# A change to a kernel

A Trainium2 kernel in raw Bass. Each change is traced through the code before it is run; then its result is given, and at the end why.

## The inputs

From the reference program:

~~~python
D_MODEL = 1024
BATCH = 1
SEQ = 256
DEPTH = 2
CHUNK = 64
N_EVEN = (DEPTH + 1) // 2
N_ODD = DEPTH // 2
EPS = 1e-6
NEG_INF = -1e30
HEAD_DIM = 64
A_HEADS = 8
A_KV_HEADS = 2
A_GROUP = A_HEADS // A_KV_HEADS
A_WINDOW = 128
A_WIN_CHUNKS = A_WINDOW // CHUNK
B_HEADS = 8
B_LEFT_CHUNKS = 8
B_MAX_REL = 256
A_Q_W = A_HEADS * HEAD_DIM
A_KV_W = A_KV_HEADS * HEAD_DIM
B_W = B_HEADS * HEAD_DIM
IN_W = A_Q_W + 2 * A_KV_W + 3 * B_W
IN_SPLITS = [A_Q_W, A_Q_W + A_KV_W, A_Q_W + 2 * A_KV_W, A_Q_W + 2 * A_KV_W + B_W, A_Q_W + 2 * A_KV_W + 2 * B_W]
MIX_W = A_Q_W + B_W
C_HEADS = 16
C_Q_LORA = 384
C_KV_LORA = 256
C_NOPE = 64
C_ROPE = 32
C_QK = C_NOPE + C_ROPE
C_V = 64
ROPE_THETA = 10000.0
Q_BLOCK = 128
D_FF = 2816
N_EXPERTS = 8
TOP_K = 2
EXPERT_FF = 3584
kernel_name = "hybrid_chunk_causal_swa_u2_mla_moe"
~~~

The reference program's inputs, by name, type and shape:

~~~text
x: float32 [1, 256, 1024]
ev_attn_norm: float32 [1, 1024]
ev_w_in: float32 [1, 1024, 2304]
ev_a_q_norm: float32 [1, 64]
ev_a_k_norm: float32 [1, 64]
ev_a_sinks: float32 [1, 8]
ev_b_q_norm: float32 [1, 64]
ev_b_k_norm: float32 [1, 64]
ev_b_rel_bias: float32 [1, 8, 513]
ev_w_out: float32 [1, 1024, 1024]
ev_ffn_norm: float32 [1, 1024]
ev_w_gate: float32 [1, 1024, 2816]
ev_w_up: float32 [1, 1024, 2816]
ev_w_down: float32 [1, 2816, 1024]
od_attn_norm: float32 [1, 1024]
od_w_dq: float32 [1, 1024, 384]
od_q_a_norm: float32 [1, 384]
od_w_uq: float32 [1, 384, 1536]
od_w_dkv: float32 [1, 1024, 288]
od_kv_a_norm: float32 [1, 256]
od_w_ukv: float32 [1, 256, 2048]
od_q_norm: float32 [1, 96]
od_k_norm: float32 [1, 96]
od_w_o: float32 [1, 1024, 1024]
od_ffn_norm: float32 [1, 1024]
od_router: float32 [1, 1024, 8]
od_e_gate: float32 [1, 8, 1024, 3584]
od_e_up: float32 [1, 8, 1024, 3584]
od_e_down: float32 [1, 8, 3584, 1024]
~~~

## The kernel

This version passes the check below. Parts that the changes do not touch are left out, as marked.

~~~python
from contextlib import ExitStack
import numpy as np
import concourse.bass as bass
from concourse import mybir
ALU = mybir.AluOpType
ACT = mybir.ActivationFunctionType
AX = mybir.AxisListType
F32 = mybir.dt.float32
F32R = mybir.dt.float32r
I32 = mybir.dt.int32
U32 = mybir.dt.uint32
P = 128
D = 1024
KD = D // P
SEQ = 256
TB = SEQ // P
# ... lines 17 to 21 left out
A_HEADS, A_KV, B_HEADS = 8, 2, 8
# ... lines 23 to 28 left out
N_EXP = 8
# ... lines 30 to 36 left out
NW = 512
RING = 7
PIECE = KD * NW
SPLITS = 4
QUARTER = PIECE // 4
LEAD = SPLITS
E_PLACES = 7 * (0, 1, 2, 3, 4) + (0, 1, 2, 3) + 9 * (0, 1, 2, 3, 4)
AHEAD = 4
HEADS0 = A_HEADS + B_HEADS
# ... lines 46 to 49 left out
E_PIECE = RING * PIECE // E_RING
# ... lines 51 to 73 left out
O_ORDER = ((0, 0), (0, 2), (0, 4), (1, 0), (0, 6), (1, 2), (1, 4), (1, 6))
O_AFTER = 2
O_TILES = {9: (0,), 12: (1,), 15: (2,), 16: (3,), 17: (4,), 18: (5,), 19: (6,), 20: (7,)}
# ... lines 77 to 79 left out
C_ID, C_TRI, C_IOTA, C_DIST, C_MASK, C_ROT = 0, 128, 256, 384, 768, 1152
C_TOK = C_ROT + TB * 2 * C_ROPE
C_ALL = C_TOK + TB
G_FWD = {0: 0, 1: KD, 2: 2 * KD, 3: 3 * KD}
# ... lines 84 to 86 left out
G_AK, G_BQ, G_BK, G_CQ, G_CK = (G_AQ + i for i in range(1, 6))
G_ALL = G_CK + 1
# ... lines 89 to 105 left out
    for b, at, keys in ((0, 0, P), (1, P, 2 * P)):
# ... lines 107 to 120 left out
def plan(w):
    pieces, quarters = [], []
    def add(stage, src, nk, n, place, kind="", c=0):
# ... lines 124 to 127 left out
        pieces.append(dict(stage=stage, src=src, nk=nk, n=n, place=place, kind=kind, c=c, per=per,
                           q0=first, q1=len(quarters)))
    def cols(ap, c0, n):
# ... lines 131 to 149 left out
    for j, (stage, src, nk, n) in enumerate(small):
# ... lines 151 to 154 left out
        at = [first + i for i, (c, _) in enumerate(O_ORDER) if c == j]
        pieces.append(dict(stage="o", src=cols(w["w_o"], j * NW, NW), nk=KD, n=NW, place=3 + j, kind="", c=j, per=2,
                           q0=at[0], q1=at[-1] + 1))
# ... lines 158 to 189 left out
def trunk(nc, a, out):
# ... lines 191 to 194 left out
    pieces, quarters = plan(weights)
# ... lines 196 to 203 left out
    with ExitStack() as ctx:
        def sb(name, shape, dt=F32):
            return ctx.enter_context(nc.sbuf_tensor(name, shape, dt))
        def sem(name):
            return ctx.enter_context(nc.semaphore(name))
        ring = sb("ring", [P, RING, PIECE])
        beside = sb("beside", [P, E_PIECE])
        w_hi = sb("w_hi", [P, SPLITS, QUARTER], F32R)
        w_lo = sb("w_lo", [P, SPLITS, QUARTER], F32R)
        flat = sb("flat", [P, 2 * TB * D])
        xres = flat[:, 0:TB * D].rearrange("p (t d) -> p t d", t=TB)
        h = sb("h", [P, TB, D])
        hT_hi = sb("hT_hi", [P, KD, SEQ], F32R)
        hT_lo = sb("hT_lo", [P, KD, SEQ], F32R)
        aT_hi = sb("aT_hi", [P, 5, SEQ], F32R)
        aT_lo = sb("aT_lo", [P, 5, SEQ], F32R)
# ... lines 220 to 224 left out
        g_cols = sb("g_cols", [P, G_ALL])
# ... lines 226 to 239 left out
        ident = cst[:, C_ID:C_ID + P]
        NORM = 66
# ... lines 242 to 249 left out
        acf = act_t[:, :, :].rearrange("p t n -> p (t n)")
# ... lines 251 to 277 left out
        bank = [ctx.enter_context(nc.psum_tensor(f"bank{i}", [P, NW], F32)) for i in range(8)]
# ... lines 279 to 284 left out
        lo_ready = sem("lo_ready")
        quarter_used = sem("quarter_used")
# ... lines 287 to 300 left out
        h_ready = sem("h_ready")
        first_hot = sem("first_hot")
        weighed = sem("weighed")
        hT_turned = sem("hT_turned")
        hT_hi_ready = sem("hT_hi_ready")
        hT_lo_ready = sem("hT_lo_ready")
        copied_act = sem("copied_act")
        copied_dve = sem("copied_dve")
        x_added = sem("x_added")
# ... lines 310 to 328 left out
        first_half = sem("first_half")
# ... lines 330 to 336 left out
        o_lo = sem("o_lo")
# ... lines 338 to 422 left out
        def o_bank(j, t):
            return bank[4 - 4 * j + t]
        first_o = pieces[stage_pieces("o")[0]]["q0"]
# ... lines 426 to 440 left out
        e_hi_at = [w_hi[:, p, :].rearrange("p (a n) -> p a n", a=8) for p in range(SPLITS)]
        e_hi_at += [hT_hi[:, :, CAP:2 * CAP]]
        e_lo_at = [w_lo[:, p, :].rearrange("p (a n) -> p a n", a=8) for p in range(SPLITS)]
        e_lo_at += [hT_lo[:, :, CAP:2 * CAP]]
        eT_hi = aT_hi[:, :, :].rearrange("p a n -> p (a n)")
        eT_lo = aT_lo[:, :, :].rearrange("p a n -> p (a n)")
# ... lines 447 to 456 left out
        spread = ones[:, :].rearrange("p (t j e) -> p t j e", t=TB, j=N_EXP)
        h_rows = nc.dram_tensor("h_rows", (SEQ, D), F32, kind="Internal").ap()
# ... lines 459 to 467 stand in the diff
        route_ready = sem("route_ready")
        gain_row_loaded = sem("gain_row_loaded")
# ... lines 470 to 478 left out
        e_once = sem("e_once")
# ... lines 480 to 502 left out
        X_ADDS = {0: 0, 1: 4, 2: 8, 3: 12}
# ... lines 504 to 524 left out
        def _(sp):
            def load_rows(which):
# ... lines 527 to 531 left out
                else:
                    sp.dma_start(sinks[:, :], a["ev_a_sinks"].to_broadcast([P, A_HEADS])).then_inc(rows_loaded, 16)
                    sp.dma_start(gq[:, :], a["od_q_norm"].to_broadcast([P, C_QK])).then_inc(rows_loaded, 16)
                    sp.dma_start(gk[:, :], a["od_k_norm"].to_broadcast([P, C_QK])).then_inc(rows_loaded, 16)
            sp.dma_start(cst[:, 0:C_TRI], const[:, 0:C_TRI]).then_inc(consts_loaded, 16)
            for half in range(2):
                cols = slice(half * NW, (half + 1) * NW)
# ... lines 539 to 543 left out
            for n, p in enumerate(pieces):
# ... lines 545 to 557 left out
                if before:
                    sp.wait_ge(lo_ready, pieces[before[-1]]["q1"])
                if p["stage"] == "ffn" and p["place"] >= 5 and all(pieces[m]["stage"] != "ffn" for m in before):
                    sp.wait_ge(pv_done, HEADS0)
# ... lines 562 to 573 left out
            for i in range(E_PIECES):
                if i < E_RING:
                    under = {i * E_PIECE // PIECE, ((i + 1) * E_PIECE - 1) // PIECE}
                    sp.wait_ge(lo_ready, max(p["q1"] for p in pieces if p["place"] in under))
                    if 5 in under or 6 in under:
                        sp.wait_ge(pv_done, HEADS)
                else:
                    sp.wait_ge(lo_ready, split_of_piece(i - E_RING))
                load(0, i, e_ring(i), e_arrived[i % E_RING])
                if i == E_RING - 1:
                    sp.wait_ge(x_added, X_ADDS[3])
                    sp.dma_start(out[0].rearrange("(t p) d -> p t d", p=P), xres[:, :, :]).then_inc(x_stored, 16)
            def load_narrow(s):
                e = sp.value_load(ids[0:1, bass.ds(upto(s, 2, 1), 1)], min_val=0, max_val=N_EXP - 1)
                for i in range(E_PIECES):
# ... lines 589 to 591 left out
                    if i < E_RING:
                        sp.wait_ge(lo_ready, upto(s, EQ, split_of_piece(E_PIECES - E_RING + i)))
                    elif is_beside(s, i - E_RING):
                        sp.wait_ge(lo_ready, split_of_piece(E_PIECES - E_RING))
# ... lines 596 to 598 left out
            def load_wide(s):
                e = sp.value_load(ids[0:1, bass.ds(upto(s, 2, 2), 1)], min_val=0, max_val=N_EXP - 1)
                for i in range(E_PIECES):
                    if i < E_RING:
                        sp.wait_ge(n_used, upto(s, E_PIECES, E_PIECES - E_RING + i + 1))
                    else:
                        sp.wait_ge(lo_ready, upto(s, EQ, EQ + split_of_piece(i - E_RING)))
# ... lines 606 to 615 left out
                load_wide((u, PLAIN))
            load_narrow((last, 0))
            sp.wait_ge(x_stored, 16)
# ... lines 619 to 653 stand in the diff
            tri = cst[:, C_TRI:C_TRI + P]
            pe.matmul(bank[5][:, 0:8], tri, mask(0), start=True, stop=True)
            pe.matmul(bank[5][:, 8:16], ones[:, :], mask(0), start=True, stop=False)
# ... lines 657 to 663 stand in the diff
                for k in range(KD):
                    for t in range(TB):
                        mm = pe.matmul(bank[1 + k // 4 * 2][:, (k % 4) * P:(k % 4 + 1) * P],
# ... lines 667 to 673 left out
            def turn_rows():
                for k in range(KD):
                    mm = pe.transpose(bank[1 + k // 4 * 2][:, (k % 4) * P:(k % 4 + 1) * P],
                                      he[:, k * P:(k + 1) * P], ident)
# ... lines 678 to 681 left out
            def quarter(s, n):
                pe.wait_ge(lo_ready, upto(s, EQ, NQ + n + 1))
# ... lines 684 to 692 left out
                mm.then_inc(quarter_used, 1)
# ... lines 694 to 801 left out
        def _(pe):
            normed = {stage_pieces(s)[0]: n for n, s in enumerate(("in", "ffn", "dq"))}
            def three(dst, hi, lo, whi, wlo, first, final):
                pe.matmul(dst, hi, whi, start=first, stop=False)
                pe.matmul(dst, lo, whi, start=False, stop=False)
                return pe.matmul(dst, hi, wlo, start=False, stop=final)
            def product(q, dst, s_hi, s_lo, ks=None):
                n, k0, kn = quarters[q]
                p = pieces[n]
                pe.wait_ge(lo_ready, q + 1)
                if n in normed:
                    pe.wait_ge(hT_lo_ready, KD * normed[n] + k0 + kn)
                for k in ks or range(k0, k0 + kn):
                    for o in range(0, p["n"], NW):
# ... lines 816 to 821 left out
                        if q in ROW_ENDS and o == 0 and k + 1 == k0 + kn:
                            mm.then_inc(first_half, 1)
                if ks is None or k0 + kn - 1 in ks:
                    mm.then_inc(quarter_used, 1)
                return mm
            def flags(p, k):
                if p["kind"] == "rows":
                    return k == 0 and p["c"] == 0, k == p["nk"] - 1 and p["c"] == 1
                if p["kind"] != "down":
                    return k == 0, k == p["nk"] - 1
                lastc = max(x["c"] for x in pieces if x["kind"] == "down")
                return k == 0 and p["c"] == 0, k == p["nk"] - 1 and p["c"] == lastc
# ... lines 834 to 837 left out
            def turn_norm(n, banks=range(4)):
                for b in banks:
                    if n == 0:
                        pe.wait_ge(x_loaded[b // 2], 16)
                    else:
                        pe.wait_ge(x_added, X_ADDS[n] - 2 * TB + TB * (b // 2 + 1))
                    for kk in range(2):
                        for t in range(TB):
                            k = 2 * b + kk
                            at = kk * SEQ + t * P
                            mm = pe.transpose(norm_bank(n, b)[:, at:at + P], xres[:, t, k * P:(k + 1) * P], ident)
                    mm.then_inc(hT_turned, 1)
            def turn_latents(ks, src, of):
                pe.wait_ge(copied_act, of["na"])
                pe.wait_ge(copied_dve, of["nd"])
                for k in ks:
                    for t in range(TB):
                        mm = pe.transpose(lat_at(k)[:, t * P:(t + 1) * P],
                                          src[:, t, (k - ks[0]) * P:(k - ks[0] + 1) * P], ident)
                mm.then_inc(lat_turned, 1)
            def o_tile(n):
                j, k0 = O_ORDER[n // 2]
                k = k0 + n % 2
                if k == 0:
                    pe.wait_ge(copied_act, lin[stage_lin("ukv")[-1][0]]["na"])
# ... lines 863 to 868 stand in the diff
                        prev = lin[i - 2]
                        pe.wait_ge(copied_act, prev["na"])
                        pe.wait_ge(copied_dve, prev["nd"])
                    p = pieces[c["piece"]]
                    for q in range(p["q0"], p["q1"]):
# ... lines 874 to 876 left out
                        if stage == "uq" and c["j"] == 0 and q == p["q1"] - 1:
                            turn_latents(range(3, 5), lkv, lin[i - 1])
            def keys_values(first, last):
                projection("ukv", lambda k, t: aT_hi[:, 3 + k, t * P:(t + 1) * P],
                           lambda k, t: aT_lo[:, 3 + k, t * P:(t + 1) * P], first, last)
            def in_quarter(q):
                i = quarters[q][0]
                if i >= 2 and quarters[q][1] == 0:
# ... lines 885 to 887 left out
            def out_quarter(q):
                n, k0, _ = quarters[q]
# ... lines 890 to 893 left out
                pe.wait_ge(o_lo, max(ORDER0.index(2 * k), ORDER0.index(2 * k + 1)) + 1)
# ... lines 895 to 897 left out
            def heads0():
# ... lines 899 to 910 left out
                for i in range(STEPS0):
# ... lines 912 to 928 left out
                    if 0 <= n < HEADS0 and n % 2:
                        pe.wait_ge(pT_ready, n + 1)
                        if n >= 3:
                            pe.wait_ge(o_lo, n - 1)
# ... lines 933 to 960 left out
            def attention(g0, g1):
                for i in range(g0, g1 + 5):
                    if i < g1:
                        qs, ks, _, w = sources(i)
                        if i >= HEADS0:
                            pe.wait_ge(k_ready, i - HEADS0 + 1)
# ... lines 967 to 995 left out
                    if g0 <= j < g1 and j % 2:
                        pe.wait_ge(pT_ready, j + 1)
                        if j >= 3:
                            pe.wait_ge(o_lo, j - 1)
# ... lines 1000 to 1041 left out
            def idle_matmuls(n):
                for _ in range(n):
                    pe.matmul(bank[6][:, 0:P], ones[:, :], ones[:, :], start=True, stop=True)
# ... lines 1045 to 1048 left out
            pe.transpose(bank[7][:, 0:G_ALL], g_rows, ident[0:G_ALL, 0:G_ALL]).then_inc(gains_turned, 1)
            idle_matmuls(3)
            turn_norm(0, (0, 1))
            idle_matmuls(6)
# ... lines 1053 to 1060 left out
            projection("dq", sT(hT_hi), sT(hT_lo))
            projection("dkv", sT(hT_hi), sT(hT_lo))
            pe.wait_ge(lat_lo, 3)
            projection("uq", sT(aT_hi), sT(aT_lo))
            pe.wait_ge(lat_lo, 5)
# ... lines 1066 to 1082 stand in the diff
                for t in range(TB):
# ... lines 1084 to 1095 stand in the diff
                act.wait_ge(quarter_used, NQ - (NQ - 1 - q) % SPLITS)
                act.activation(e_hi_at[q], eights(e_quarter(q)), ACT.Copy)\
# ... lines 1098 to 1111 stand in the diff
                                   bias=ss[:, 2 + t:3 + t], scale=1.0 / D)
            o.then_inc(norm_sqrt, 1)
            act.activation(rt[:, 0:1], eps[:, 0:1], ACT.Exp)
            for q in range(AHEAD - 2, AHEAD):
                first_split(q)
            act.wait_ge(h_ready, 2)
# ... lines 1118 to 1120 left out
            for t in range(TB):
                o = act.activation(route[:, 13, t:t + 1], route[:, 12, t:t + 1], ACT.Exp,
                                   scale=rinv[:, NORM + t:NORM + t + 1])
            o.then_inc(e_once, 1)
            def take_gathered(first):
                for m in range(2):
                    act.wait_ge(rows_turned, first + m)
                    act.activation(hT_hi[:, 4 * m:4 * m + 4, 0:CAP],
                                   bank[1 + 2 * m][:, :].rearrange("p (a n) -> p a n", a=4), ACT.Copy)\
# ... lines 1130 to 1132 left out
            def split(s, n):
# ... lines 1134 to 1137 left out
                act.wait_ge(quarter_used, upto(s, EQ, NQ + same_place_before(n) + 1))
                act.activation(e_hi_at[place_of(n)], eights(e_quarter(n)), ACT.Copy).then_inc(hi_ready, 1)
            def next_pair_taken(s, slot):
                act.wait_ge(y_ready, upto(s, 2, slot + 1))
                act.wait_ge(idx_ready, upto(s, 2, slot + 2))
                act.activation(cur_pair, next_pair, ACT.Copy).then_inc(gate_taken, 1)
            def wide(s):
# ... lines 1145 to 1149 left out
                for n in range(EQ):
                    if n + AHEAD < EQ:
                        split(s, n + AHEAD)
                    if n == 4 and opening(s):
                        act.wait_ge(idx_ready, 1)
                        act.activation(cur_pair, next_pair, ACT.Copy).then_inc(gate_taken, 1)
                    ended = ended_banks("gate", n)
                    if ended:
                        act.wait_ge(quarter_used, upto(s, EQ, NQ + n + 1))
# ... lines 1159 to 1170 left out
                act.wait_ge(quarter_used, upto(s, EQ, NQ + EQ))
                act.wait_ge(gate_taken, upto(s, 2, 1))
                act.wait_ge(idx_taken, upto(s, 2, 1))
                for half in range(2):
                    o = act.activation(ye[:, half * NW:(half + 1) * NW], bank[D_BANK[half]][:, :], ACT.Copy,
                                       scale=gate_cur)
                o.then_inc(y_ready, 1)
                next_pair_taken(s, 0)
            def narrow(s, after):
                act.wait_ge(gate_taken, upto(s, 2, 2))
                for b, (at, n) in enumerate(N_BLOCKS):
# ... lines 1182 to 1185 left out
                    act.activation(n_act[:, at:at + n], bank[b][:, 0:n], ACT.Silu, scale=rinv_cur).then_inc(n_silu, 1)
                for g, (first, tiles) in enumerate(N_TURNS):
                    act.wait_ge(n_turned, upto(s, 4, g + 1))
                    act.activation(n_actT[:, first * P:(first + tiles) * P], bank[N_T_BANK[g % 2]][:, 0:tiles * P],
                                   ACT.Copy).then_inc(n_actT_ready, 1)
# ... lines 1191 to 1197 left out
                act.activation(ye[:, 0:NW], bank[N_D_BANK][:, :], ACT.Copy, scale=gate_cur).then_inc(y_ready, 1)
# ... lines 1199 to 1214 left out
        def _(act):
# ... lines 1216 to 1221 left out
            def split_to(q1):
                while split[0] < min(q1, NQ):
                    q = split[0]
                    n, k0, kn = quarters[q]
# ... lines 1226 to 1234 left out
                    if q >= SPLITS:
                        act.wait_ge(quarter_used, q - SPLITS + 1)
# ... lines 1237 to 1241 left out
            def square_sums(n):
# ... lines 1243 to 1246 left out
                else:
                    act.wait_ge(x_added, X_ADDS[n])
# ... lines 1249 to 1251 left out
                act.activation(rt[:, NORM:NORM + TB], ss[:, NORM:NORM + TB], ACT.Sqrt, bias=eps[:, 0:1],
                               scale=1.0 / D).then_inc(norm_sqrt, 1)
            def norm(n):
# ... lines 1255 to 1259 left out
                for k in range(KD):
# ... lines 1261 to 1268 left out
                    act.activation(hT_hi[:, k, :], bank[k // 2][:, (k % 2) * SEQ:(k % 2 + 1) * SEQ], ACT.Copy,
                                   scale=g_cols[:, G_FWD[n] + k:G_FWD[n] + k + 1]).then_inc(hT_hi_ready, 1)
# ... lines 1271 to 1274 left out
            def projection(stage, then=None):
                for i, c in stage_lin(stage):
# ... lines 1277 to 1279 left out
                    if not c["add"]:
                        act.wait_ge(quarter_used, p["q1"])
                        scale = 1.0
                        if stage in FACTOR:
                            col, ready, n = FACTOR[stage]
                            act.wait_ge(ready, n)
                            scale = rinv[:, col:col + 1]
# ... lines 1287 to 1314 left out
            def heads0():
                act.wait_ge(rows_loaded, 48)
                for i in range(STEPS0):
                    for u in (0, 1) if i == 0 else ():
# ... lines 1319 to 1321 left out
                        if turns_k(u):
                            o = act.activation(kT_of(u), src[:, SEQ:2 * SEQ], ACT.Copy,
                                               scale=g_cols[:, G_AK:G_AK + 1])
# ... lines 1325 to 1342 left out
                    if i in TURN_STEP:
# ... lines 1344 to 1348 left out
                        else:
                            act.activation(qT0[:, u % 2, :], bank[0][:, 0:SEQ], ACT.Copy,
                                           scale=g_cols[:, G_BQ:G_BQ + 1])
                            act.activation(kT_of(u), bank[0][:, SEQ:2 * SEQ], ACT.Copy,
                                           scale=g_cols[:, G_BK:G_BK + 1]).then_inc(qkT_ready, 2)
# ... lines 1354 to 1412 left out
            def ffn():
                for n in stage_pieces("ffn"):
# ... lines 1415 to 1420 left out
                    if p["kind"] == "gate":
                        act.wait_ge(quarter_used, p["q1"])
                        act.wait_ge(rinv_ready, 2)
                        for t in range(TB):
                            s = act.activation(gs[:, t, 0:p["n"]], bank[gate_bank(c) + t][:, 0:p["n"]], ACT.Silu,
                                               scale=rinv[:, NORM + t:NORM + t + 1])
# ... lines 1427 to 1449 left out
            def lat_high(ks):
                act.wait_ge(lat_turned, 1 if ks[0] == 0 else 2)
# ... lines 1452 to 1464 left out
            act.activation(rt[:, 2:4], ss[:, 2:4], ACT.Sqrt, bias=eps[:, 0:1], scale=1.0 / Q_LORA).then_inc(lat_ss, 1)
# ... lines 1466 to 1485 left out
            for i, c in stage_lin("uq"):
# ... lines 1487 to 1493 left out
                act.wait_ge(quarter_used, p["q1"])
                act.wait_ge(lat_rinv, 1)
                act.activation(qc[:, 0, c["j"] * NW:(c["j"] + 1) * NW], bank[4 + 2 * (i % 2)][:, :], ACT.Copy,
                               scale=rinv[:, 2:3]).then_inc(copied_act, 1)
# ... lines 1498 to 1505 left out
            def key_value_out(j):
                i, c = stage_lin("ukv")[j]
                act.wait_ge(quarter_used, first_ukv + j + 1)
                for t in range(TB if j > 1 else 1):
                    act.activation(kv[:, t, j * NW:(j + 1) * NW], bank[4 + 2 * (i % 2) + t][:, :], ACT.Copy,
                                   scale=rinv[:, 64 + t:65 + t]).then_inc(copied_act, 1)
# ... lines 1512 to 1534 left out
            attention(HEADS0, HEADS)
            experts_act(act, link)
        def rope(eng, v, turned, table, link):
# ... lines 1538 to 1541 left out
            for at in (0, half):
                o = eng.tensor_tensor(turned[:, :, at:at + half], v[:, :, half - at:C_ROPE - at],
                                      table[:, C_ROPE + at:C_ROPE + at + half].unsqueeze(1).to_broadcast(heads),
                                      ALU.mult)
            link(o)
            link(eng.tensor_tensor(v, v, table[:, 0:C_ROPE].unsqueeze(1).to_broadcast([P, n, C_ROPE]),
                                   ALU.mult))
# ... lines 1549 to 1592 stand in the diff
                link(dve.tensor_reduce(m, src, AX.X, ALU.max))
                for t in range(TB):
# ... lines 1595 to 1600 left out
                    link(dve.scalar_tensor_tensor(R(3), R(2), -3e38, raw, ALU.mult, ALU.add))
            dve.tensor_tensor(route[:, 12, 0:TB], route[:, 11, 0:TB], route[:, 10, 0:TB], ALU.subtract)
            dve.tensor_tensor(R(0), R(2), R(4), ALU.add).then_inc(mask_ready, 1)
# ... lines 1604 to 1611 stand in the diff
            for t in range(TB):
                o = dve.scalar_tensor_tensor(R(3)[:, t, :], bank[5][:, 16:24], cst[:, C_TOK + t:C_TOK + t + 1],
                                             R(9)[:, t, :], ALU.add, ALU.mult)
            link(o)
            link(dve.tensor_tensor(R(8), R(3), R(5), ALU.add))
            iota = cst[:, C_IOTA:C_IOTA + CAP]
            for t in range(TB):
                o = dve.tensor_scalar(oh[:, t, 0:CAP], iota, R(8)[:, t, 0:1], None, ALU.is_equal)
            o.then_inc(first_hot, 1)
            dve.wait_ge(norm_sqrt, 4)
            dve.reciprocal(rinv[:, NORM:NORM + TB], rt[:, NORM:NORM + TB]).then_inc(rinv_ready, 1)
            dve.tensor_scalar(pick_t[:, :, 0:1], cst[:, C_TOK:C_TOK + TB].unsqueeze(2), -NOBODY, None, ALU.add)
            dve.tensor_scalar(lower, lower, 2.0 * NOBODY, None, ALU.add)
# ... lines 1625 to 1631 stand in the diff
                dve.tensor_scalar(idx_next, bank[7][:, 0:1], NOBODY, None, ALU.add)
                dve.tensor_copy(next_pair, bank[7][:, 1:3]).then_inc(idx_ready, 1)
            def take_halves_placed():
                dve.tensor_scalar(idx_next, bank[7][:, 0:1], 2.0, lower, ALU.mult, ALU.add)
                dve.tensor_copy(next_pair, bank[7][:, 1:3]).then_inc(idx_ready, 1)
            def take_gathered(first):
                for m in range(2):
                    dve.wait_ge(e_hi, first + m)
# ... lines 1640 to 1646 stand in the diff
            link(dve.scalar_tensor_tensor(key[:, 1:], cnt[:, 0, 1:], float(N_EXP), cst[:, C_IOTA + 1:C_IOTA + N_EXP],
                                          ALU.mult, ALU.subtract))
            by_e = [P, N_EXP, N_EXP]
            link(dve.tensor_tensor(higher, key.unsqueeze(1).to_broadcast(by_e), key.unsqueeze(2).to_broadcast(by_e),
# ... lines 1651 to 1658 left out
            def split(s, n):
                dve.wait_ge(hi_ready, upto(s, EQ, NQ + n + 1))
                dve.tensor_tensor(e_lo_at[place_of(n)], eights(e_quarter(n)), e_hi_at[place_of(n)].bitcast(F32),
                                  ALU.subtract).then_inc(lo_ready, 1)
            def next_cur(s, slot):
                at = bass.ds(upto(s, 2, slot + 1), 1)
                dve.tensor_copy(pick_t[:, :, 1:2], gate_t[:, :, at])
                dve.tensor_copy(cur[:, :].unsqueeze(2), pos_t[:, :, at]).then_inc(cur_ready, 1)
# ... lines 1667 to 1671 left out
            def wide(s):
# ... lines 1673 to 1678 left out
                for n in range(EQ):
# ... lines 1680 to 1682 left out
                    if ended:
                        dve.wait_ge(quarter_used, upto(s, EQ, NQ + n + 1))
# ... lines 1685 to 1741 left out
        def _(dve):
# ... lines 1743 to 1752 left out
            def split_to(q1):
                while split[0] < min(q1, NQ):
                    q = split[0]
                    n, k0, kn = quarters[q]
# ... lines 1757 to 1760 left out
                    dve.tensor_tensor(w_lo[:, q % SPLITS, 0:m], ring[:, p["place"], at:at + m],
                                      w_hi[:, q % SPLITS, 0:m].bitcast(F32), ALU.subtract).then_inc(lo_ready, 1)
                    split[0] += 1
            def norm(n):
# ... lines 1765 to 1771 left out
                for k in range(KD):
# ... lines 1773 to 1776 left out
                    dve.wait_ge(hT_hi_ready, KD * n + 2 * (k // 2) + 2)
                    dve.scalar_tensor_tensor(hT_lo[:, k, :], bank[k // 2][:, (k % 2) * SEQ:(k % 2 + 1) * SEQ],
                                             g_cols[:, G_FWD[n] + k:G_FWD[n] + k + 1], hT_hi[:, k, :].bitcast(F32),
                                             ALU.mult, ALU.subtract).then_inc(hT_lo_ready, 1)
# ... lines 1781 to 1785 left out
            def projection(stage, then=None):
                for i, c in stage_lin(stage):
# ... lines 1788 to 1794 stand in the diff
                            col = FACTOR[stage][0] + 1
                            o = dve.tensor_scalar(d, src, rinv[:, col:col + 1], None, ALU.mult)
                        else:
                            o = dve.tensor_copy(d, src)
                        o.then_inc(copied_dve, 1)
                        if then is not None:
# ... lines 1801 to 1806 stand in the diff
                            then(c["j"])
            def in_evict(i):
                dve.wait_ge(quarter_used, pieces[i]["q1"])
                dst, src = in_copy(i, 1)
                dve.tensor_scalar(dst, src, rinv[:, NORM + 1:NORM + 2], None, ALU.mult).then_inc(copied_dve, 1)
            def sums(i):
# ... lines 1813 to 1830 left out
                if i == 1:
# ... lines 1832 to 1835 left out
                    dve.tensor_tensor(v, v, r.to_broadcast([P, TB, A_KV, HD]), ALU.mult).then_inc(queries_ready, 1)
# ... lines 1837 to 1843 left out
            def heads0():
                dve.wait_ge(rows_loaded, 48)
                link(dve.tensor_scalar(sinks_neg[:, :], sinks[:, :], -1.0, None, ALU.mult))
                for i in range(STEPS0):
# ... lines 1848 to 1888 left out
                    if 0 <= n < HEADS0 and n % 2:
                        if n < A_HEADS:
                            for m in (n - 1, n):
                                g = ORDER0[m]
                                dve.wait_ge(o_hi, m + 1)
                                dve.tensor_tensor(o_place0(aT_lo, hT_lo, g), o_psum0(m),
                                                  o_place0(aT_hi, hT_hi, g).bitcast(F32), ALU.subtract)\
                                   .then_inc(o_lo, 1)
                        else:
                            dve.wait_ge(o_hi, n + 1)
                            dve.tensor_tensor(hT_lo[:, n // 2, :], bank[3][:, 0:SEQ],
                                              hT_hi[:, n // 2, :].bitcast(F32), ALU.subtract).then_inc(o_lo, 2)
# ... lines 1901 to 1909 left out
                for half in range(2):
                    if half == 0:
                        dve.wait_ge(first_half, 1)
                    else:
                        dve.wait_ge(quarter_used, pieces[stage_pieces("out")[-1]]["q1"])
                    for t in range(TB):
                        xs = xres[:, t, half * NW:(half + 1) * NW]
                        dve.tensor_tensor(xs, xs, bank[4 + 2 * t + half][:, :], ALU.add).then_inc(x_added, 1)
            def attention(g0, g1):
                dve.wait_ge(rows_loaded, 48)
                dve.wait_ge(tables_loaded, 16)
                for i in range(g0, g1 + 5):
# ... lines 1922 to 1955 left out
                    if g0 <= j < g1 and j % 2:
# ... lines 1957 to 1959 left out
                        dve.tensor_tensor(hT_lo[:, m, :], pair, hT_hi[:, m, :].bitcast(F32),
                                          ALU.subtract).then_inc(o_lo, 2)
# ... lines 1962 to 2019 left out
            def lat_low(ks):
                for k in ks:
                    dve.wait_ge(lat_hi, (2, 2, 3, 5, 5)[k])
                    col = G_QA + k
                    dve.scalar_tensor_tensor(aT_lo[:, k, :], lat_at(k), g_cols[:, col:col + 1],
                                             aT_hi[:, k, :].bitcast(F32), ALU.mult, ALU.subtract).then_inc(lat_lo, 1)
# ... lines 2026 to 2049 left out
            for i, c in stage_lin("uq"):
                p = pieces[c["piece"]]
                split_to(p["q1"] - 1 + LEAD - (c["j"] == 2))
                dve.wait_ge(quarter_used, p["q1"])
# ... lines 2054 to 2067 left out
            def key_value_out(j):
                i, c = stage_lin("ukv")[j]
                dve.wait_ge(quarter_used, first_ukv + j + 1)
# ... lines 2071 to 2107 left out
        def _(pool):
# ... lines 2109 to 2145 left out
            def make_k(c):
                if c >= KBUFS:
                    pool.wait_ge(qk_turned, HEADS0 + c - KBUFS + 1)
# ... lines 2149 to 2165 left out
                    pool.wait_ge(head_rinv, 3)
                make_k(c)
            pool.wait_ge(pv_done, HEADS)
# ... lines 2169 to 2174 stand in the diff
            link(pool.memset(zero_u, 0))
            R = lambda i: route[:, i, :].rearrange("p (t e) -> p t e", e=N_EXP)
            wide = lambda v: v.unsqueeze(2).to_broadcast([P, TB, N_EXP])
# ... lines 2178 to 2189 left out
            for b in range(2):
                at = [P, PAIRS, N_EXP]
                o = pool.tensor_tensor(chosen[:, :, b, :], rank.unsqueeze(1).to_broadcast(at),
# ... lines 2193 to 2278 left out
~~~

## The check

Each version is built for the chip and then run in the instruction-level simulator with its race detector on. The run must end, and the outputs must be finite and agree with the reference within bounds. A version can fail by a data race, a semaphore race, a deadlock, NaN or inf, wrong values, a read of memory that it has not written, or a refusal by the build. The simulator fills memory that was never written with NaN and refuses most reads of bytes that still belong to an earlier tile. The race detector takes semaphore waits and drains, with what follows from them, as order. Queue order serves between TensorE's matmuls and transposes, except in the row-tile case below; on another engine it does not order a compute instruction's write after an earlier compute instruction's read, whatever the distance. It also counts as data races, when nothing orders them, two engines on one PSUM bank and 32-partition quadrant, reads included; two matmuls from different row tiles of one tiling mode into one bank and quadrant; and two Pool instructions in which different Q7 cores both read or both write the same 16 partitions, the cores being counted from each operand's start partition. A wait on an engine's compute instruction covers its earlier compute instructions. Most reads of SBUF or PSUM bytes last written under another tensor's name are refused, padding included.

## Change 1, to the kernel above

~~~diff
--- before.py
+++ after.py
@@ -459,9 +459,11 @@
         h_halves = h_rows.rearrange("s (b d) -> (s b) d", b=2)
         out_halves = out[0].rearrange("s (b d) -> (s b) d", b=2)
         router = y[:, 0:KD * N_EXP]
-        logitsT = y[0:N_EXP, NW:NW + SEQ]
+        router_gained = y[:, KD * N_EXP:2 * KD * N_EXP]
+        xT_all = beside[:, 0:KD * SEQ].rearrange("p (k s) -> p k s", k=KD)
         logits_done = sem("logits_done")
-        logits_copied = sem("logits_copied")
+        router_ready = sem("router_ready")
+        o_block = sem("o_block")
         spare_ready = sem("spare_ready")
         mask_ready = sem("mask_ready")
         counted = sem("counted")
@@ -619,35 +621,39 @@
         def lat_at(k):
             b, half = (k // 2, k % 2) if k < 3 else (2, k - 3)
             return bank[b][:, half * SEQ:(half + 1) * SEQ]
-        def late_bank(k):
-            return bank[(2, 3, 0, 5)[k - KD // 2]]
+        def xT(ks, cols):
+            return xT_all[:, ks, cols]
+        def late_half(m):
+            return bank[3][:, m * SEQ:(m + 1) * SEQ].rearrange("p (a n) -> p a n", a=2)
         def experts_pe(pe, three, turn_norm):
             def idle_matmuls(n):
                 for _ in range(n):
                     pe.matmul(bank[6][:, :], aT_hi[:, 1, 0:P], aT_hi[:, 1:3, :].rearrange("p a n -> p (a n)"),
                               start=True, stop=True)
-            def logits(k):
-                pe.wait_ge(hT_lo_ready, 3 * KD + k + 1)
-                es = slice(k * N_EXP, (k + 1) * N_EXP)
-                return three(bank[4][0:N_EXP, 0:SEQ], aT_hi[:, 0, es], aT_lo[:, 0, es], hT_hi[:, k, :], hT_lo[:, k, :],
-                             k == 0, k == KD - 1)
-            for k in range(KD // 2):
-                logits(k)
-            for t in range(TB):
+            def turn_late(t):
+                pe.wait_ge(hT_hi_ready, 3 * KD + 2)
                 pe.wait_ge(x_added, X_ADDS[3] - TB + t + 1)
                 for k in range(KD // 2, KD):
-                    mm = pe.transpose(late_bank(k)[:, t * P:(t + 1) * P], xres[:, t, k * P:(k + 1) * P], ident)
-                    if t == TB - 1:
-                        mm.then_inc(hT_turned, 1)
-            idle_matmuls(3)
-            for k in range(KD // 2, KD):
-                mm = logits(k)
-            mm.then_inc(logits_done, 1)
-            pe.wait_ge(logits_copied, 1)
-            for t in range(TB):
-                mm = pe.transpose(bank[4][:, SEQ + t * N_EXP:SEQ + (t + 1) * N_EXP],
-                                  logitsT[:, t * P:(t + 1) * P], ident[0:N_EXP, 0:N_EXP])
-            mm.then_inc(logits_done, 1)
+                    at = (k - KD // 2) * P
+                    mm = pe.transpose(bank[2 + t][:, at:at + P], xres[:, t, k * P:(k + 1) * P], ident)
+                mm.then_inc(hT_turned, 1)
+            def logits(t, ks):
+                for k in ks:
+                    mm = pe.matmul(bank[4][:, SEQ + t * N_EXP:SEQ + (t + 1) * N_EXP],
+                                   xT_all[:, k, t * P:(t + 1) * P],
+                                   router_gained[:, k * N_EXP:(k + 1) * N_EXP], start=(k == 0), stop=(k == KD - 1))
+                return mm
+            first_half, last_half = range(KD // 2), range(KD // 2, KD)
+            turn_late(0)
+            pe.wait_ge(router_ready, 1)
+            logits(0, first_half)
+            turn_late(1)
+            pe.wait_ge(hT_hi_ready, 3 * KD + 3)
+            logits(0, last_half)
+            logits(1, first_half)
+            pe.wait_ge(hT_hi_ready, 3 * KD + 4)
+            pe.wait_ge(hT_lo_ready, 3 * KD + 1)
+            logits(1, last_half).then_inc(logits_done, 1)
             idle_matmuls(9)
             pe.wait_ge(mask_ready, 1)
             mask = lambda t: route[:, 0, t * N_EXP:(t + 1) * N_EXP]
@@ -657,7 +663,7 @@
             pe.matmul(bank[5][:, 8:16], tri, mask(1), start=False, stop=True)
             pe.matmul(bank[5][:, 16:24], ones[:, :], mask(0), start=True, stop=False)
             pe.matmul(bank[5][:, 16:24], ones[:, :], mask(1), start=False, stop=True).then_inc(counted, 1)
-            idle_matmuls(6)
+            idle_matmuls(4)
             def first_rows():
                 pe.wait_ge(h_ready, 2)
                 pe.wait_ge(first_hot, 1)
@@ -863,6 +869,20 @@
                     pe.wait_ge(copied_dve, lin[stage_lin("ukv")[-1][0]]["nd"])
                 pe.wait_ge(o_lo, HEADS0 + 2 * k + 2)
                 product(first_o + n // 2, lambda t, half: o_bank(j, t), sT(hT_hi), sT(hT_lo), (k,))
+            def o_last_quarter():
+                n = len(O_ORDER) - 1
+                j, k0 = O_ORDER[n]
+                q = first_o + n
+                p = pieces[quarters[q][0]]
+                pe.wait_ge(lo_ready, q + 1)
+                pe.wait_ge(o_lo, HEADS0 + 2 * k0 + 4)
+                for t in range(TB):
+                    for k in (k0, k0 + 1):
+                        at = (k - k0) * NW
+                        rows = slice(t * P, (t + 1) * P)
+                        mm = three(o_bank(j, t)[:, :], hT_hi[:, k, rows], hT_lo[:, k, rows],
+                                   w_hi[:, q % SPLITS, at:at + NW], w_lo[:, q % SPLITS, at:at + NW], *flags(p, k))
+                    mm.then_inc(quarter_used if t == TB - 1 else o_block, 1)
             def projection(stage, s_hi, s_lo, first=0, last=NW):
                 for i, c in stage_lin(stage)[first:last]:
                     if i >= 2:
@@ -1066,17 +1086,19 @@
             keys_values(0, 3)
             pe.wait_ge(queries_ready, 3)
             attention(HEADS0, HEADS)
-            for n in range(max(O_TILES[20]) + 1, 2 * len(O_ORDER)):
+            for n in range(max(O_TILES[20]) + 1, 2 * len(O_ORDER) - 2):
                 o_tile(n)
                 if n == 2 * O_ORDER.index((0, 6)) + 1 + O_AFTER:
                     turn_norm(3, (0, 1))
+            o_last_quarter()
             experts_pe(pe, three, turn_norm)
         def eights(ap):
             return ap.rearrange("p (a n) -> p a n", a=8)
         def experts_act(act, link):
-            act.wait_ge(gain_row_loaded, 32)
-            act.activation(aT_hi[:, 0, 0:KD * N_EXP], router, ACT.Copy)\
-               .then_inc(e_once, 1)
+            for m in range(2):
+                act.wait_ge(hT_turned, 4 * 3 + m + 1)
+                act.activation(xT(slice(2 * m, 2 * m + 2), slice(0, SEQ)),
+                               bank[2 + m][:, :].rearrange("p (a n) -> p a n", a=2), ACT.Copy).then_inc(hT_hi_ready, 1)
             act.activation(rt[:, 0:1], eps[:, 0:1], ACT.Sqrt)
             def half_squares(half, col):
                 act.wait_ge(x_added, X_ADDS[3] - TB + TB * half)
@@ -1084,12 +1106,6 @@
                     o = act.activation(gsf[:, t * NW:(t + 1) * NW], xres[:, t, half * NW:(half + 1) * NW], ACT.Square,
                                        accum_out=ss[:, col + t:col + t + 1])
                 return o
-            def high(k):
-                late = k >= KD // 2
-                act.wait_ge(hT_turned, 4 * 3 + (k - 1 if late else k // 2 + 1))
-                src = late_bank(k)[:, 0:SEQ] if late else bank[2 + k // 2][:, (k % 2) * SEQ:(k % 2 + 1) * SEQ]
-                act.activation(hT_hi[:, k, :], src, ACT.Copy,
-                               scale=g_cols[:, G_FWD[3] + k:G_FWD[3] + k + 1]).then_inc(hT_hi_ready, 1)
             def first_split(q):
                 if new_piece(q):
                     act.wait_ge(e_arrived[piece_at(q)], 16)
@@ -1098,14 +1114,14 @@
                    .then_inc(hi_ready, 1)
             link(half_squares(0, 0))
             act.activation(ss[:, 2:2 + TB], ss[:, 0:TB], ACT.Identity, bias=eps[:, 0:1], scale=1.0 / D)
-            for k in range(KD // 2):
-                if k % 2 == 0:
-                    act.wait_ge(quarter_used, first_o + O_ORDER.index((1, k)) + 1)
-                high(k)
-            for q in range(AHEAD - 2):
-                first_split(q)
-            for k in range(KD // 2, KD):
-                high(k)
+            first_split(0)
+            act.wait_ge(hT_turned, 4 * 3 + 3)
+            act.activation(xT(slice(KD // 2, KD), slice(0, P)), bank[2][:, :].rearrange("p (a n) -> p a n", a=4),
+                           ACT.Copy).then_inc(hT_hi_ready, 1)
+            act.wait_ge(hT_turned, 4 * 3 + 4)
+            act.activation(xT(slice(KD // 2, KD // 2 + 2), slice(P, SEQ)), late_half(0), ACT.Copy)\
+               .then_inc(hT_hi_ready, 1)
+            first_split(1)
             link(half_squares(1, NORM))
             for t in range(TB):
                 o = act.activation(rt[:, NORM + t:NORM + t + 1], ss[:, NORM + t:NORM + t + 1], ACT.Sqrt,
@@ -1549,44 +1565,34 @@
             return eng.tensor_tensor(v, v, turned, ALU.add)
         def experts_dve(dve, projection, split_to, link):
             R = lambda i: route[:, i, :].rearrange("p (t e) -> p t e", e=N_EXP)
-            def low(k):
-                late = k >= KD // 2
-                dve.wait_ge(hT_hi_ready, KD * 3 + (k + 1 if late else 2 * (k // 2) + 2))
-                src = late_bank(k)[:, 0:SEQ] if late else bank[2 + k // 2][:, (k % 2) * SEQ:(k % 2 + 1) * SEQ]
-                dve.scalar_tensor_tensor(hT_lo[:, k, :], src,
-                                         g_cols[:, G_FWD[3] + k:G_FWD[3] + k + 1], hT_hi[:, k, :].bitcast(F32),
-                                         ALU.mult, ALU.subtract).then_inc(hT_lo_ready, 1)
             def first_split(q):
                 dve.wait_ge(hi_ready, NQ + q + 1)
                 dve.tensor_tensor(e_lo_at[q], eights(e_quarter(q)),
                                   e_hi_at[q].bitcast(F32), ALU.subtract).then_inc(lo_ready, 1)
-            def gained(half):
-                at = slice(half * NW, (half + 1) * NW)
-                for t in range(TB):
-                    o = dve.tensor_tensor(h[:, t, at], xres[:, t, at], acf[:, at], ALU.mult)
-                o.then_inc(h_ready, 1)
             def between(j):
                 if j == 0:
                     split_to(NQ)
                     dve.wait_ge(gain_row_loaded, 32)
-                    dve.wait_ge(e_once, 1)
-                    dve.tensor_tensor(aT_lo[:, 0, 0:KD * N_EXP], router, aT_hi[:, 0, 0:KD * N_EXP].bitcast(F32),
-                                      ALU.subtract)
+                    by_k = lambda v: v.rearrange("p (k e) -> p k e", e=N_EXP)
+                    dve.tensor_tensor(by_k(router_gained), by_k(router),
+                                      g_cols[:, G_FWD[3]:G_FWD[3] + KD].unsqueeze(2).to_broadcast([P, KD, N_EXP]),
+                                      ALU.mult).then_inc(router_ready, 1)
                     dve.wait_ge(x_added, X_ADDS[3] - TB)
-                    gained(0)
+                    for t in range(TB):
+                        o = dve.tensor_tensor(h[:, t, 0:NW], xres[:, t, 0:NW], acf[:, 0:NW], ALU.mult)
+                    o.then_inc(h_ready, 1)
             projection("o", between)
-            for k in range(KD):
-                low(k)
+            dve.wait_ge(hT_turned, 4 * 3 + 4)
+            dve.tensor_copy(xT(slice(KD // 2 + 2, KD), slice(P, SEQ)), late_half(1)).then_inc(hT_lo_ready, 1)
             first_split(0)
-            dve.wait_ge(logits_done, 1)
-            dve.tensor_copy(logitsT, bank[4][0:N_EXP, 0:SEQ]).then_inc(logits_copied, 1)
+            first_split(1)
             dve.memset(key[:, 0:1], float(N_EXP * SEQ * TB))
             dve.tensor_reduce(lower, ident[:, CAP_N:], AX.X, ALU.add)
             below = cst[:, C_IOTA:C_IOTA + N_EXP].unsqueeze(1).to_broadcast([P, TB, N_EXP])
             link(dve.tensor_scalar(R(14), below, -float(N_EXP), None, ALU.add))
             wide = lambda v: v.unsqueeze(2).to_broadcast([P, TB, N_EXP])
             raw = bank[4][:, SEQ:SEQ + TB * N_EXP].rearrange("p (t e) -> p t e", e=N_EXP)
-            dve.wait_ge(logits_done, 2)
+            dve.wait_ge(logits_done, 1)
             for n, (src, hot, top) in enumerate(((raw, 2, 10), (R(3), 4, 11))):
                 m = route[:, top, 0:TB]
                 first = route[:, top, TB:2 * TB]
@@ -1604,8 +1610,6 @@
             dve.wait_ge(mask_ready, 1)
             dve.tensor_scalar(R(7), R(0), 2.0, -1.0, ALU.mult, ALU.add)
             link(dve.tensor_scalar(R(9), R(0), -1.0, 1.0, ALU.mult, ALU.add))
-            dve.wait_ge(x_added, X_ADDS[3])
-            gained(1)
             dve.wait_ge(counted, 1)
             earlier = bank[5][:, 0:TB * N_EXP].rearrange("p (t e) -> p t e", e=N_EXP)
             dve.tensor_tensor(R(5), earlier, R(7), ALU.mult)
@@ -1625,7 +1629,7 @@
             dve.wait_ge(rinv_ready, 4)
             dve.tensor_copy(pick_t[:, :, 2:3], rinv[:, NORM:NORM + TB].unsqueeze(2))
             link(dve.tensor_copy(cnt[:, 0, :], bank[5][:, 16:24]))
-            dve.wait_ge(e_once, 2)
+            dve.wait_ge(e_once, 1)
             link(dve.tensor_scalar(route[:, 15, 0:TB], route[:, 13, 0:TB], 1.0, None, ALU.add))
             dve.reciprocal(route[:, 15, 0:TB], route[:, 15, 0:TB]).then_inc(weighed, 1)
             def take_placed():
@@ -1640,7 +1644,6 @@
                     dve.tensor_tensor(hT_lo[:, 4 * m:4 * m + 4, 0:CAP],
                                       bank[1 + 2 * m][:, :].rearrange("p (a n) -> p a n", a=4),
                                       hT_hi[:, 4 * m:4 * m + 4, 0:CAP].bitcast(F32), ALU.subtract).then_inc(e_lo, 1)
-            first_split(1)
             first_split(2)
             take_gathered(1)
             first_split(AHEAD - 1)
@@ -1788,7 +1791,8 @@
                     p = pieces[c["piece"]]
                     for q in range(p["q0"], p["q1"]):
                         split_to(q + LEAD)
-                    dve.wait_ge(quarter_used, p["q1"])
+                    if not (c["add"] and c["j"] == 1):
+                        dve.wait_ge(quarter_used, p["q1"])
                     if not c["add"]:
                         d, src = dest[stage](1, c["j"], c["n"]), bank[5 + 2 * (i % 2)][:, 0:c["n"]]
                         if stage in FACTOR:
@@ -1801,6 +1805,8 @@
                             then(c["j"])
                     else:
                         for t in range(TB):
+                            if c["j"] == 1:
+                                dve.wait_ge(*((o_block, 1) if t == 0 else (quarter_used, p["q1"])))
                             xs = xres[:, t, c["j"] * NW:(c["j"] + 1) * NW]
                             dve.tensor_tensor(xs, xs, o_bank(c["j"], t)[:, :], ALU.add).then_inc(x_added, 1)
                         if then is not None:
@@ -2169,6 +2175,11 @@
             pool.dma_start(acf[:, 0:D], a["od_ffn_norm"].to_broadcast([P, D])).then_inc(gain_row_loaded, 16)
             pool.dma_start(router.rearrange("p (k e) -> p k e", e=N_EXP),
                            a["od_router"][0].rearrange("(k p) e -> p k e", p=P)).then_inc(gain_row_loaded, 16)
+            pool.wait_ge(gain_row_loaded, 32)
+            for t in range(TB):
+                pool.wait_ge(x_added, X_ADDS[3] - TB + t + 1)
+                o = pool.tensor_tensor(h[:, t, NW:], xres[:, t, NW:], acf[:, NW:D], ALU.mult)
+            o.then_inc(h_ready, 1)
             def gather(dst, src):
                 pool.indirect_dma_start(dst, None, src, bass.IndirectOffsetOnAxis(ap=idx_next, axis=0),
                                         bounds_check=src.shape[0] - 1, oob_is_err=False).then_inc(gathered, 16)
~~~

### Trace

1. Hunks in order.
   - Setup: `router_gained` = `y[:, 64:128]`, `xT_all` = first 2048 floats of `beside`, new semaphores `router_ready` and `o_block`; `logitsT` and `logits_copied` go.
   - TensorE experts: `turn_late` into banks 2 and 3, direct fp32 `logits` into bank 4 columns 256 to 271, `idle_matmuls(6)` becomes 4.
   - `o_last_quarter` on banks 0 and 1; the `o_tile` loop stops two tiles earlier.
   - ScalarE: copies of banks 2 and 3 into `xT`; `high` removed; `e_once` loses one increment.
   - VectorE: `low` and `gained` removed; `router_gained` made; `late_half(1)` copied; split order moved.
   - VectorE projection: for `j == 1`, waits on `o_block` then `quarter_used`.
   - Pool: second half of `h`, with an `h_ready` increment.

2. Does `o_last_quarter` compute the same tiles? `O_TILES[20]` is `(7,)`, so the loop runs n = 8 to 13, and tiles 14 and 15 form the last entry `(1, 6)`. There k0 = 6, k = 6, 7, and `at` = 0, 512 inside a QUARTER of 1024. The old wait for k = 7 was `HEADS0 + 16`; the new one is `HEADS0 + 2*6 + 4`, also +16. `flags` gives start False for both and stop at k = 7. `quarter_used` rises once, at t = 1. `turn_norm(3, (0, 1))` is called at n = 2*4+1+2 = 11, still inside the loop. The product is unchanged.

3. Can VectorE read an o bank while TensorE writes it? `o_bank(1, t)` is `bank[0 + t]`. `o_block` rises on the last matmul of t = 0 in bank 0, while t = 1 goes to bank 1. VectorE waits `(o_block, 1)` before bank 0 and `(quarter_used, p["q1"])` before bank 1. The banks differ, so this overlap is sound. `x_added` goes 10, 11, 12.

4. Does the early transpose of xres see finished rows and free banks? `turn_norm(3, ...)` waits `x_added` 12 - 4 + 2 = 10 and raises `hT_turned` to 13 and 14. ScalarE waits for 13 and 14, copies `bank[2]` and `bank[3]` (the old source expression `bank[2 + k // 2]` agrees) and raises `hT_hi_ready` to 25 and 26. `turn_late(0)` waits 26 and `x_added` 11, then fills bank 2 with k = 4 to 7 of t = 0 and brings `hT_turned` to 15. `turn_late(1)` waits `x_added` 12, fills bank 3 with t = 1, and brings it to 16. Both banks had been read out first.

5. Is every `xT` block written before its logits matmul?
   - `logits(0, first_half)`: k 0 to 3, covered by 26, with `router_ready` 1 for the weights.
   - `logits(0, last_half)`: k 4 to 7, columns 0 to 127, covered by 27.
   - `logits(1, first_half)`: again 26.
   - `logits(1, last_half)`: k 4, 5 by 28, and k 6, 7 by `hT_lo_ready` 25.

   All eight k blocks for both t are accounted for. The matmul operands are both F32, [128,128] against [128,8].

6. Do the two logit groups in bank 4 clear each other? The Trainium skill's PSUM page says a first matmul clears the written bits over the whole bank in its quadrants. Group 0 finishes k = 7 before group 1 issues k = 0, and only bits are cleared, so the data of columns 256 to 263 stays. The former content, `o_bank(0, 0)`, was read before `x_added` 10. No fault here.

7. Who reads bank 3 after `turn_late(1)`? `late_half(m)` is `bank[3][:, m*256:(m+1)*256]`, so both halves lie in one 2 KiB bank across all four quadrants. ScalarE: `act.wait_ge(hT_turned, 4 * 3 + 4)`, then an activation reading `late_half(0)`. VectorE: `dve.wait_ge(hT_turned, 4 * 3 + 4)`, then `tensor_copy` reading `late_half(1)`. Does anything order one read against the other? ScalarE's read raises `hT_hi_ready` to 28, which VectorE does not await there; VectorE's raises `hT_lo_ready`, which only TensorE awaits. VectorE's preceding waits are on `quarter_used` and `o_block`; ScalarE's preceding ones are `hT_turned` 15 and those of `first_split(0)`, none of which follows from VectorE's copy. Both are released by the same transpose completion at 16.

8. Does disjointness of columns excuse step 7? The PSUM page states that ScalarE read with VectorE read on one bank and quadrant collides, disjoint columns included, and the check counts reads. The removed `low(k)` waited on `hT_hi_ready` before VectorE touched a bank that ScalarE was reading; that wait went with it. The pair is unordered on every schedule.

9. Pool's new product: it reads `xres`, `acf` and writes `h`, all SBUF, after `gain_row_loaded` 32 and `x_added` 11 and 12. `h_ready` gets one increment from VectorE and one from Pool; the printed waits are for 2, which needs both. Two SBUF inputs start at partition 0, so the cores keep to their own partitions. ScalarE reads `xres` beside it, which is harmless.

10. Router: `router_gained` occupies columns 64 to 127 of `y`, written by VectorE after `gain_row_loaded` 32, with g_cols broadcast over eight experts. `e_once` now has one increment before the wait for 1, so no stall. `first_split(1)` on ScalarE still precedes VectorE's `first_split(1)` and needs nothing from it. `beside`'s loads in left-out lines cannot be checked fully.

11. Weighing: arithmetic, counts and the `xT` hand-offs hold, and no circular wait appears in the printed lines. The fault is the same-bank read pair on bank 3, met as soon as `hT_turned` reaches 16, with no semaphore path between the two reads. The forecast is a PSUM bank conflict reported as a data race.

Verdict before the run: it fails with a data race (chance of passing: 5 in 100).

### Result

The version failed with a data race.

~~~text
PsumBankConflict: PSUM bank conflict (core 0): Activation READ(bank3) and the earlier DVE READ(bank3) both use PSUM bank 3, partitions 0-31, and nothing orders them: the earlier instruction is DVE instruction #552 and engine Activation is only synchronized with DVE instructions through #551.
Prior Instruction I-10531 : DVE TensorCopy wait:S[hT_turned]>=16 out=[dt.float32@beside_set+1664:[[3584, 128], [256, 2], [1, 128]]] in=[dt.float32@bank3_set+256:[[512, 128], [1, 256]]]  update:S[hT_lo_ready]++1
Current Instruction I-8204 : ACT Activation wait:S[hT_turned]>=16 out=[dt.float32@beside_set+1152:[[3584, 128], [256, 2], [1, 128]]] in=[dt.float32@bank3_set:[[512, 128], [1, 256]], 0, 1, 0] func=ActivationFunctionType.Copy  update:S[hT_hi_ready]++1
~~~

## Trying a fix

Step 7 found it: DVE I-10531, `late_half(1)`, and Activation I-8204, `late_half(0)`, read bank 3 after `hT_turned` 16, and DVE #552 is unawaited. VectorE must wait for ScalarE's `hT_hi_ready` 28, which implies 16; the reverse order would delay both `hT_hi_ready` 28 and `first_split(1)`.

~~~diff
--- before.py
+++ after.py
@@ -1583,5 +1583,5 @@
                     o.then_inc(h_ready, 1)
             projection("o", between)
-            dve.wait_ge(hT_turned, 4 * 3 + 4)
+            dve.wait_ge(hT_hi_ready, 3 * KD + 4)
             dve.tensor_copy(xT(slice(KD // 2 + 2, KD), slice(P, SEQ)), late_half(1)).then_inc(hT_lo_ready, 1)
             first_split(0)
~~~

ScalarE raises `hT_hi_ready` from 24 to 28 with its four copies, the last being `late_half(0)`, so VectorE's read follows it and, through it, the transposes. ScalarE waits there only on loads, TensorE, its own earlier work and earlier VectorE work, so no cycle appears. The remaining risk is a second fault behind this one, likely around `beside` or `h`, whose other uses are partly left out. Chance of passing: 80 in 100.

The patched version failed with a data race.

~~~text
RaceCondition: Single-core race (core 0)
WRITE(act_t) without proper synchronization with prior op READ(act_t) which is Pool instruction #105, but this WRITE is only synchronized with Pool instructions through #101.
Prior Instruction I-11980 :  PL TensorTensor wait:S[x_added]>=12 out=[dt.float32@h_set+1536:[[2048, 128], [1, 512]]] in=[dt.float32@flat_set+1536:[[4096, 128], [1, 512]], dt.float32@act_t_set+512:[[1024, 128], [1, 512]]] op=AluOpType.mult  update:S[h_ready]++1
[cut]
~~~

### A second try, on top of the first

The bank 3 conflict is gone, and a second fault that it hid now shows. Pool #105, I-11980, is the new t = 1 product: `h_set+1536` from `flat_set+1536` and `act_t_set+512`, the latter being `acf[:, NW:D]`. The cut message does not name the writer of `act_t`. Most likely it is VectorE, writing `oh` if that lies over `act_t`. The change took VectorE's own `gained(1)` out of the place before `dve.wait_ge(counted, 1)`; `counted` comes from TensorE before its `first_rows` waits for `h_ready` 2, so VectorE reaches `oh` knowing nothing of #105. A repair must order it after Pool's read. `h_ready` 2 needs VectorE's and Pool's increments; waiting where `gained(1)` stood covers every later VectorE write.

~~~diff
--- before.py
+++ after.py
@@ -1611,4 +1611,5 @@
             dve.tensor_scalar(R(7), R(0), 2.0, -1.0, ALU.mult, ALU.add)
             link(dve.tensor_scalar(R(9), R(0), -1.0, 1.0, ALU.mult, ALU.add))
+            dve.wait_ge(h_ready, 2)
             dve.wait_ge(counted, 1)
             earlier = bank[5][:, 0:TB * N_EXP].rearrange("p (t e) -> p t e", e=N_EXP)
~~~

VectorE has already issued its own `h_ready` increment, and Pool's product waits only for `gain_row_loaded` 32 and `x_added` 12, both due before this point, so the wait cannot close a cycle. ScalarE already awaits `h_ready` 2. The weak point is the unnamed writer: if it is not VectorE or something that follows from it, the race stays. A third hidden fault is possible too. Chance of passing: 80 in 100.

The patched version passed the check.

The run confirms that both orders satisfy the check; it was not run on a chip. The patches cure both faults: VectorE's late copy follows ScalarE's read, giving up their overlap. Naming `oh` as writer was a guess at left-out lines; the pass shows only that the writer follows from VectorE's wait. If `oh` is the writer, the wait could stand directly before its loop, leaving the preceding `route` products free.

## Why change 1 failed

The first rule stands in the check's text and in the Trainium skill's PSUM page: two engines on one bank and quadrant, with nothing that orders their accesses, can collide, reads and disjoint columns included. Before the change, VectorE's `low(k)` waited for ScalarE's `hT_hi_ready`, so the two engines' reads of one late bank had an order.

The second rule is that a write over bytes which another engine still reads needs a semaphore path from that read. Before the change VectorE read the second half of `acf` itself, in `gained(1)`, and, if `oh` is the writer, the linked instructions between the two put the write after that read. With the product on Pool, its completion is told by `h_ready`, which VectorE raises but does not await in the printed lines. The message names the read and the tensor, but the lines that would show which instruction writes `act_t` are not printed.

A chip would be harmed if the reads overlap: the PSUM page measured ScalarE reads with VectorE reads raising `PSUM_COLLISION` and mostly returning wrong data. This kernel was not run on a chip.

The trace in hindsight. The forecast was right. Step 7 decided it, and step 8 closed the excuse of disjoint columns. Step 9 fell short: it checked what Pool's product waits for and who awaits its result, but not who later overwrites its input `acf`. Step 11 therefore weighed one fault where there were two, and the second showed once the first was mended.

The counts agree: `x_added` 10, 11, 12; `hT_turned` 13 to 16; `hT_hi_ready` 25 to 28; `hT_lo_ready` 25. Step 10 left the loads into `beside` open because their lines are left out. The patched version keeps `xT_all` there and passes, so the check raised no objection to it.

To carry over. When a PSUM evacuation is divided between ScalarE and VectorE, work out the bank and the 32-partition quadrants of each slice: accesses by the two engines to one bank and quadrant need an order, even when both are reads of disjoint columns. The order may come from a direct wait or through a third engine; a common semaphore value that releases both gives none. When work moves to another engine, also ask who later overwrites what it reads.
